# A change to a kernel

A Trainium2 kernel in raw Bass. Each change is traced through the code before it is run; then its result is given, and at the end why.

## The inputs

From the reference program:

~~~python
D_MODEL = 1024
BATCH = 1
SEQ = 512
DEPTH = 2
EPS = 1e-6
RWKV_HEADS = 8
RWKV_HEAD_DIM = 64
RWKV_DIM = RWKV_HEADS * RWKV_HEAD_DIM
DECAY_LORA = 64
AAA_LORA = 64
GATE_LORA = 160
RWKV_IN = 3 * RWKV_DIM + DECAY_LORA + AAA_LORA + GATE_LORA
GN_EPS = 64e-5
MLA_HEADS = 4
MLA_NOPE = 64
MLA_ROPE = 32
MLA_QK = MLA_NOPE + MLA_ROPE
MLA_V = 64
MLA_DIM = MLA_HEADS * MLA_V
Q_LORA = 192
KV_LORA = 128
MLA_IN = Q_LORA + KV_LORA + MLA_ROPE
ROPE_THETA = 10000.0
Q_BLOCK = 128
GMLP_GROUPS = 4
GMLP_GROUP_DIM = 64
GMLP_DIM = GMLP_GROUPS * GMLP_GROUP_DIM
CHUNK = 128
GMLP_IN = 2 * GMLP_DIM
N_IN = RWKV_IN + MLA_IN + GMLP_IN
D_MIX = RWKV_DIM + MLA_DIM + GMLP_DIM
MEM_TOKENS = 256
MEM_HEADS = 4
MEM_HEAD_DIM = 64
MEM_DIM = MEM_HEADS * MEM_HEAD_DIM
N_GROUPS = 4
EXPERTS_PER_GROUP = 8
N_EXPERTS = N_GROUPS * EXPERTS_PER_GROUP
TOP_K = 2
D_EXPERT = 512
MOE_BLOCK = 128
kernel_name = 'hybrid_rwkv7_mla_gmlp_memxattn_hmoe'
~~~

The reference program's inputs, by name, type and shape:

~~~text
x: float32 [1, 512, 1024]
mem: float32 [1, 256, 1024]
positions: int32 [1, 512]
norm_mix_g: float32 [2, 1024]
w_in: float32 [2, 1024, 2688]
shift_mu: float32 [2, 1824]
rwkv_w0: float32 [2, 512]
rwkv_w_up: float32 [2, 64, 512]
rwkv_a0: float32 [2, 512]
rwkv_a_up: float32 [2, 64, 512]
rwkv_g_up: float32 [2, 160, 512]
rwkv_k_k: float32 [2, 512]
rwkv_k_a: float32 [2, 512]
rwkv_r_k: float32 [2, 8, 64]
rwkv_ln_g: float32 [2, 512]
rwkv_ln_b: float32 [2, 512]
mla_q_norm_g: float32 [2, 192]
mla_w_uq: float32 [2, 192, 384]
mla_kv_norm_g: float32 [2, 128]
mla_w_ukv: float32 [2, 128, 512]
mla_q_g: float32 [2, 96]
mla_k_g: float32 [2, 96]
gmlp_v_norm_g: float32 [2, 256]
gmlp_ws: float32 [2, 4, 128, 128]
gmlp_b: float32 [2, 4, 128]
w_out: float32 [2, 1024, 1024]
mem_norm_g: float32 [1024]
mem_w_kv: float32 [1024, 512]
mem_k_g: float32 [64]
norm_mem_g: float32 [2, 1024]
mem_w_q: float32 [2, 1024, 256]
mem_q_g: float32 [2, 64]
mem_w_o: float32 [2, 256, 1024]
norm_ffn_g: float32 [2, 1024]
moe_w_group: float32 [2, 1024, 4]
moe_b_group: float32 [2, 4]
moe_w_expert: float32 [2, 1024, 32]
moe_b_expert: float32 [2, 32]
moe_w1: float32 [2, 32, 1024, 512]
moe_w3: float32 [2, 32, 1024, 512]
moe_w2: float32 [2, 32, 512, 1024]
~~~

## The kernel

This version passes the check below. Parts that the changes do not touch are left out, as marked.

~~~python
import numpy as np
import concourse.bass as bass
from concourse import mybir
from contextlib import ExitStack
F32 = mybir.dt.float32
I32 = mybir.dt.int32
ALU = mybir.AluOpType
ACT = mybir.ActivationFunctionType
AX = mybir.AxisListType.X
P = 128
DEPTH, SEQ, D = 2, 512, 1024
NT = SEQ // P
KD = D // P
# ... lines 14 to 18 left out
NG, NE, EPG = 4, 32, 8
DE = 512
HM = DE // P
CAP = 64
# ... lines 23 to 42 left out
class Chain:
    def __init__(self, sem):
        self.sem, self.n = sem, 0
    def on(self, eng):
        def step(ins):
            self.n += 1
            ins.then_inc(self.sem, 1)
            eng.wait_ge(self.sem, self.n)
        return step
def build(nc, xT_d, memT_d, pos_d, inv_d, colp_d, memcol_d, w_in_d, lora_d, gup_d, gup2_d, wuq_d, wukv_d, wsT_d,
          gb_d, w_out_d, wkv_d, wm_d, wr_d, br_d, we_d, out_d):
    ctx = ExitStack()
    with ctx:
# ... lines 56 to 60 left out
        def sem(name):
            stage.append(held[0].enter_context(nc.semaphore(name)))
            return stage[-1]
# ... lines 64 to 81 left out
        B = [ctx.enter_context(nc.psum_tensor(f"bank{i}", [P, 512], F32)) for i in range(8)]
        xT = sb("xT", [P, KD, SEQ])
        hT = sb("hT", [P, KD, SEQ])
        ring = sb("ring", [P, 6, 4096])
        arena = sb("arena", [P, 10880])
        ident = sb("ident", [P, P])
# ... lines 88 to 91 left out
        before = sb("before", [P, P])
# ... lines 93 to 96 left out
        scan_keep = sb("scan_keep", [P, SEQ])
        slot_iota = sb("slot_iota", [P, SEQ])
        slot0 = sb("slot0", [P, NE])
# ... lines 100 to 107 left out
        wr = sb("wr", [P, KD, NG + NE])
        brb = sb("brb", [P, NG + NE])
# ... lines 110 to 115 left out
        small = sb("small", [P, 640])
# ... lines 117 to 147 left out
        vch, ach, gch = Chain(s_vc), Chain(s_ac), Chain(s_gp)
# ... lines 149 to 152 left out
        with nc.Block() as block:
            @block.sync
            def _(eng):
# ... lines 156 to 160 left out
                eng.dma_start(small[:, 0:HALF], inv_d).then_inc(s_in, 16)
# ... lines 162 to 244 left out
            def _(eng):
# ... lines 246 to 254 left out
                eng.activation(small[:, 256:512], B[0][:, 0:MEM], ACT.Sqrt, bias=epsc[:, 0:1]).then_inc(s_mrt, 1)
# ... lines 256 to 259 left out
                for i in range(2):
                    eng.wait_ge(s_mkv, 3 + i)
                    eng.activation(memV[:, i, :], B[2 + i][:, 0:MEM], ACT.Copy).then_inc(s_mev, 1)
# ... lines 263 to 294 left out
        s_vc, s_ac, s_gp = layer_sem("dve_order_l"), layer_sem("act_order_l"), layer_sem("pool_order_l")
        vch, ach, gch = Chain(s_vc), Chain(s_ac), Chain(s_gp)
        s_par = layer_sem("params_loaded")
        s_sq, s_sqd = layer_sem("squares"), layer_sem("squares_summed")
        s_rt, s_h = layer_sem("norm_root"), layer_sem("h_ready")
# ... lines 300 to 303 left out
        s_e = [layer_sem(f"expert_weights{u}") for u in range(6)]
        with nc.Fori(0, DEPTH) as layer:
# ... lines 306 to 337 left out
            def norm_scale(eng, n0, gain):
# ... lines 339 to 341 left out
                for k in range(KD):
                    eng.scalar_tensor_tensor(out=hT[:, k, :], in0=xT[:, k, :], scalar=col(gain, k), in1=B[4][:, :],
                                             op0=ALU.mult, op1=ALU.mult).then_inc(s_h, 1)
# ... lines 345 to 390 left out
            with nc.Block() as block:
                @block.sync
                def _(eng):
# ... lines 394 to 403 left out
                    eng.dma_start(wr[:, :, :], wr_d[lay].rearrange("a p k n -> p (a k) n")).then_inc(s_par, 16)
                    eng.dma_start(brb[:, :], br_d[lay].broadcast_to([P, NG + NE])).then_inc(s_par, 16)
# ... lines 406 to 411 left out
                def _(eng):
                    a = ach.on(eng)
                    def evict(n):
# ... lines 415 to 417 left out
                        if shifted:
# ... lines 419 to 421 left out
                            eng.activation(shp[:, m % 2, 1:SEQ + 1], B[n % 4][:, :], ACT.Copy).then_inc(s_pad, 1)
                        else:
                            eng.activation(dest[j][0:w, :], B[n % 4][0:w, :], ACT.Copy).then_inc(s_pad, 1)
# ... lines 425 to 466 left out
                    for i in range(NT):
                        eng.wait_ge(s_pj, NTILE + i + 1)
                        eng.activation(gv[:, i, :], B[(NTILE + i) % 4][:, 0:256], ACT.Copy)
                        eng.activation(kr[:, i, :], B[(NTILE + i) % 4][:, 256:288], ACT.Copy).then_inc(s_pad, 1)
# ... lines 471 to 553 left out
                def _(eng):
# ... lines 555 to 589 left out
                    for n, j in enumerate(TILE_ORDER):
# ... lines 591 to 594 left out
                        for k in range(KD):
                            if n == 0:
                                eng.wait_ge(s_h, k + 1)
# ... lines 598 to 639 left out
            with nc.Block() as block:
                @block.tensor
                def _(eng):
# ... lines 643 to 656 left out
                    for n0 in (0, 2):
# ... lines 658 to 692 left out
                        for L in range(6):
                            m = level_rows(L)
                            for q in range(4):
                                if L:
                                    eng.wait_ge(s_xa, levels + 4 * (L - 1) + q + 1)
                                if L == 5:
                                    for h in range(4):
                                        last = nc.tensor.transpose(B[4 + q][:, h * P:(h + 1) * P],
                                                                   quarter(XU, q)[:, h, :], ident[:, :])
# ... lines 702 to 766 left out
                def _(eng):
                    for n0 in (0, 2):
                        if n0:
                            eng.wait_ge(s_y, n0)
                        for i in range(3 * n0, 3 * n0 + 6):
                            dst = (Vt, Bt, Kt)[i % 3][(i // 3) % 2]
                            eng.wait_ge(s_tr, i + 1)
                            eng.activation(dst, B[i % 2][:, :], ACT.Copy).then_inc(s_tc, 1)
                        for q in range(4):
                            eng.wait_ge(s_xt, 4 * n0 + q + 1)
                            eng.activation(quarter(XU, q), four(B[4 + (q + 2) % 4][:, :]),
                                           ACT.Copy).then_inc(s_xc, 1)
                        for q in range(4):
                            eng.wait_ge(s_xt, 4 * n0 + 4 + q + 1)
                            eng.activation(quarter(XL, q), four(B[4 + q][:, :]), ACT.Copy).then_inc(s_xc, 1)
                        for s in range(2):
                            eng.wait_ge(s_wb, n0 + s + 1)
                            eng.activation(flat(Wm[s]), B[s][:, :], ACT.Copy).then_inc(s_wbc, 1)
                        for s in range(2):
                            n = n0 + s
                            eng.wait_ge(s_u, n + 1)
                            eng.activation(flat(Um), B[2][:, :], ACT.Copy).then_inc(s_uc, 1)
                            if s:
                                eng.wait_ge(s_y, n)
                                eng.activation(rT[:, :, (n - 1) * P:n * P], fours(B[6][:, :]),
                                               ACT.Copy).then_inc(s_yc, 1)
                        eng.wait_ge(s_y, n0 + 2)
                        eng.activation(rT[:, :, (n0 + 1) * P:(n0 + 2) * P], fours(B[7][:, :]),
                                       ACT.Copy).then_inc(s_yc, 1)
                @block.vector
                def _(eng):
                    v = vch.on(eng)
                    k = 0
                    for n0 in (0, 2):
                        if n0:
                            eng.wait_ge(s_y, n0)
                        for s in range(2):
# ... lines 804 to 811 left out
                            v(eng.tensor_tensor(XL[s], big[s][:, :, 0, :],
                                                pair1[:, :].unsqueeze(1).to_broadcast([P, RH, P]), ALU.mult))
                            eng.tensor_tensor(XL[s], XL[s], ident[:, :].unsqueeze(1).to_broadcast([P, RH, P]),
# ... lines 815 to 819 left out
                        for L in range(6):
                            m = level_rows(L)
                            shape = [m.stop, 4, 32 >> L, 2 << L]
                            for q in range(4):
                                k += 1
                                eng.wait_ge(s_t1, k)
                                eng.tensor_tensor(odd4(quarter(T1, q)[m], L), odd4(four(B[q][m, :]), L),
                                                  lvl[m, L, :].rearrange("p (a j) -> p a j", j=2 << L)
                                                  .unsqueeze(1).to_broadcast(shape), ALU.mult).then_inc(s_tm, 1)
# ... lines 829 to 836 left out
                        for s in range(2):
# ... lines 838 to 853 left out
                            for e in range(2):
                                rows = slice(64 * e, 64 * e + 64)
                                last = eng.tensor_tensor(STb[(n + 1) % 2][rows, :, 64 * e:64 * e + 64], Stmp[rows],
                                                         fexp[rows, :, n:n + 1].to_broadcast([64, RC, RN]), ALU.mult)
                            last.then_inc(s_stc, 1)
                            if n < NT - 2:
                                v(eng.tensor_tensor(ST[:, :, :], Stmp,
                                                    fexp[:, :, n:n + 1].to_broadcast([P, RC, RN]), ALU.mult))
# ... lines 862 to 864 left out
            with nc.Block() as block:
# ... lines 866 to 885 left out
                def _(eng):
# ... lines 887 to 889 left out
                    eng.activation(small[:, 628:629], epsc[:, 0:1], ACT.Sqrt)
# ... lines 891 to 893 left out
                def _(eng):
                    v = vch.on(eng)
# ... lines 896 to 898 left out
                    for c in range(RC):
# ... lines 900 to 908 left out
                        v(eng.tensor_tensor(hT[:, c, :], X2[:, c, :], B[c][:, :], ALU.mult))
# ... lines 910 to 926 left out
            lat = small[:, 0:12]
            qk_rs = small[:, 16:48]
            g_rs = small[:, 48:64]
            mx, sm = small[:, 64:80], small[:, 80:96]
            lat_w = small[:, 100:103]
# ... lines 932 to 944 left out
            SC = float(QK) ** -0.5
            def copy_probs(eng, n):
# ... lines 947 to 950 left out
                eng.activation(PT[h % 2][:, 0:i + 1, i * P:(i + 1) * P],
                               B[2 + n % 2][:, 0:(i + 1) * P].rearrange("p (j q) -> p j q", q=P),
                               ACT.Copy).then_inc(s_pc, 1)
            def mla_out(eng, h):
                rows = slice(64 * (h % 2), 64 * (h % 2) + 64)
                eng.wait_ge(s_pv, h + 1)
                eng.activation(hT[rows, 4 + h // 2, :], B[4 + h % 2][rows, :], ACT.Copy).then_inc(s_oc, 1)
# ... lines 958 to 963 left out
            def flip_probs(eng, n):
# ... lines 965 to 967 left out
                for j in range(n % NT + 1):
                    last = nc.tensor.transpose(B[2 + n % 2][:, j * P:(j + 1) * P],
                                               Pm[n % 2][:, j * P:(j + 1) * P], ident[:, :])
                last.then_inc(s_pt, 1)
            def pv(eng, h):
# ... lines 973 to 976 left out
                for j in range(NT):
                    last = nc.tensor.matmul(B[4 + h % 2][rows, j * P:SEQ], v_sb[:, j, h * 64:(h + 1) * 64],
                                            PT[h % 2][:, j, j * P:SEQ], start=j == 0, stop=j == NT - 1)
                last.then_inc(s_pv, 1)
            with nc.Block() as block:
# ... lines 982 to 993 left out
                def _(eng):
                    g = gch.on(eng)
# ... lines 996 to 1001 left out
                    eng.tensor_tensor(wsm, wsm, mask4[:, 2:3, :].to_broadcast([P, 4, P]),
                                      ALU.mult).then_inc(s_ws, 1)
                @block.scalar
                def _(eng):
                    a = ach.on(eng)
# ... lines 1007 to 1011 left out
                    for i in range(NT):
                        eng.wait_ge(s_up, i + 1)
                        eng.wait_ge(s_l4, 1)
                        eng.activation(q_sb[:, i, :, :], B[1 + i][:, 0:384].rearrange("p (h n) -> p h n", h=HEADS),
                                       ACT.Copy, scale=lat[:, 2 * i:2 * i + 1]).then_inc(s_upc, 1)
                    for i in range(NT):
                        eng.wait_ge(s_up, 4 + i + 1)
                        src = B[(5 + i) % 8][:, :].rearrange("p (h n) -> p h n", h=HEADS)
                        eng.activation(k_sb[:, i, :, 0:NOPE], src[:, :, 0:NOPE], ACT.Copy,
                                       scale=lat[:, 2 * i + 1:2 * i + 2])
                        eng.activation(v_sb[:, i, :].rearrange("p (h n) -> p h n", h=HEADS), src[:, :, NOPE:P],
                                       ACT.Copy, scale=lat[:, 2 * i + 1:2 * i + 2]).then_inc(s_upc, 1)
# ... lines 1024 to 1027 left out
                    for z, src in enumerate((q_sb, k_sb)):
# ... lines 1029 to 1037 left out
                    for z in range(8):
                        eng.wait_ge(s_qt, z + 1)
                        dst = (qT if z < 4 else kTm)[0:QK, z % 4, :]
                        eng.activation(dst, B[z][0:QK, :], ACT.Copy,
# ... lines 1042 to 1059 left out
                def _(eng):
                    v = vch.on(eng)
                    for z, (t, c) in enumerate(((t14, 0), (cq2, 1))):
# ... lines 1063 to 1070 left out
                    cos_b = cosT[:, :, :].unsqueeze(2).to_broadcast([P, NT, HEADS, HALF])
                    sin_b = sinT[:, :, :].unsqueeze(2).to_broadcast([P, NT, HEADS, HALF])
# ... lines 1073 to 1078 left out
                    v(eng.tensor_copy(k_sb[:, :, :, NOPE:QK], kr[:, :, :].unsqueeze(2).to_broadcast(
# ... lines 1080 to 1091 left out
                    v(eng.tensor_reduce(g_rs, gsq, AX, ALU.add))
                    eng.sem_inc(s_gs, 1)
                    for z in range(2):
                        eng.wait_ge(s_r1, z + 1)
                        v(eng.tensor_reduce(qk_rs[:, 16 * z:16 * z + 16], qk_sq, AX, ALU.add))
# ... lines 1097 to 1100 left out
                    for z, t in enumerate((q_sb, k_sb)):
                        f = t.rearrange("p i h n -> p (i h) n")
                        eng.tensor_tensor(f, f, qk_rs[:, 16 * z:16 * z + 16].unsqueeze(2).to_broadcast(
                            [P, 16, QK]), ALU.mult).then_inc(s_qn, 1)
                    f = gv.rearrange("p i (g n) -> p (i g) n", n=RN)
                    eng.tensor_tensor(f, f, g_rs.unsqueeze(2).to_broadcast([P, 16, RN]), ALU.mult).then_inc(s_gn, 1)
                    n = 0
                    for h in range(HEADS):
                        for i in range(NT):
                            w = (i + 1) * P
                            eng.wait_ge(s_sc, n + 1)
                            v(eng.tensor_reduce(mx[:, n:n + 1], B[n % 2][:, 0:w], AX, ALU.max))
# ... lines 1113 to 1118 left out
                    for c in range(2):
                        eng.wait_ge(s_sp, c + 1)
                        v(eng.scalar_tensor_tensor(out=gtmp.rearrange("p (n t) -> p n t", t=P),
                                                   in0=B[6 + c][:, :].rearrange("p (n t) -> p n t", t=P),
                                                   scalar=col("gv_g", c),
                                                   in1=gbb[:, c:c + 1, :].to_broadcast([P, NT, P]),
                                                   op0=ALU.mult, op1=ALU.add))
                        v(eng.tensor_tensor(hT[:, 6 + c, :], gtmp, uT[:, c, :], ALU.mult))
                @block.tensor
                def _(eng):
# ... lines 1129 to 1149 left out
                    for z in range(8):
                        eng.wait_ge(s_qn, z // 4 + 1)
                        src = (q_sb, k_sb)[z // 4]
                        for i in range(NT):
                            last = nc.tensor.transpose(B[z][0:QK, i * P:(i + 1) * P], src[:, i, z % 4, :], ident[:, :])
# ... lines 1155 to 1167 left out
                    for h in range(HEADS):
                        for i in range(NT):
# ... lines 1170 to 1174 left out
                            nc.tensor.matmul(B[n % 2][:, w - P:w], ident[:, :], causal[:, :], start=False,
# ... lines 1176 to 1192 left out
            mxx, smx = small[:, 0:16], small[:, 16:32]
            xf = small[:, 32:48]
# ... lines 1195 to 1199 left out
            s_xf, s_xg, s_xv, s_xo = sem("x_flipped"), sem("x_flip_copied"), sem("x_pv"), sem("x_out")
            SCX = float(RN) ** -0.5
# ... lines 1202 to 1207 left out
            def expert_row(e):
                return bass.ds(layer * NE + e, 1)
# ... lines 1210 to 1212 left out
            def flip_x(eng, h):
                eng.wait_ge(s_xn, h + 1)
                if h:
                    eng.wait_ge(s_xg, 2 * h)
                for m in range(2):
                    for i in range(NT):
                        last = nc.tensor.transpose(B[4 + m][:, i * P:(i + 1) * P],
                                                   Px[h % 2][:, i, m * P:(m + 1) * P], ident[:, :])
                    last.then_inc(s_xf, 1)
            def pv_x(eng, h):
                rows = slice(64 * (h % 2), 64 * (h % 2) + 64)
                eng.wait_ge(s_xg, 2 * (h + 1))
# ... lines 1225 to 1230 left out
            def copy_x(eng, h):
                for m in range(2):
# ... lines 1233 to 1235 left out
                    eng.activation(PXT[h % 2][:, m, :], B[4 + m][:, :], ACT.Copy).then_inc(s_xg, 1)
            def out_x(eng, h):
                rows = slice(64 * (h % 2), 64 * (h % 2) + 64)
                eng.wait_ge(s_xv, h + 1)
                eng.activation(oX[rows, h // 2, :], B[6 + h % 2][rows, :], ACT.Copy).then_inc(s_xo, 1)
            def norm_x(eng, v, h):
                eng.wait_ge(s_xe, 4 * (h + 1))
                v(eng.reciprocal(smx[:, 4 * h:4 * h + 4], smx[:, 4 * h:4 * h + 4]))
                eng.tensor_tensor(Px[h % 2], Px[h % 2],
                                  smx[:, 4 * h:4 * h + 4].unsqueeze(2).to_broadcast([P, NT, MEM]),
                                  ALU.mult).then_inc(s_xn, 1)
            with nc.Block() as block:
                @block.sync
                def _(eng):
                    for j in range(3):
                        load_unit(eng, 0, j, 0, s_e[j])
                @block.tensor
                def _(eng):
                    for z in range(2):
                        eng.wait_ge(s_wo[z], 16)
                    for c in range(KD):
                        if c >= 4:
                            eng.wait_ge(s_or, c - 3)
                        for k in range(KD):
                            last = nc.tensor.matmul(B[c % 4][:, :], w_out[:, k, c * P:(c + 1) * P], hT[:, k, :],
# ... lines 1261 to 1265 left out
                    for c in range(2):
                        for k in range(KD):
                            if c == 0:
                                eng.wait_ge(s_h, KD + k + 1)
                            last = nc.tensor.matmul(B[c][:, :], wmq[:, k, c * P:(c + 1) * P], hT[:, k, :], start=k == 0,
# ... lines 1271 to 1309 left out
                def _(eng):
                    a = ach.on(eng)
# ... lines 1312 to 1337 left out
                def _(eng):
                    v = vch.on(eng)
# ... lines 1340 to 1357 left out
                    for h in range(HEADS):
                        eng.wait_ge(s_xs, h + 1)
                        for z in range(2):
                            last = eng.tensor_reduce(mxx[:, 4 * h + 2 * z:4 * h + 2 * z + 2],
                                                     B[2 * (h % 2) + z][:, :].rearrange("p (i m) -> p i m", i=2),
                                                     AX, ALU.max)
# ... lines 1364 to 1372 left out
            GE = 4
            GS = GE * CAP
            selg = [arena[:, 4096 + 1024 * z:5120 + 1024 * z].rearrange("p (i s) -> p i s", i=NT) for z in range(2)]
            xgg = [hT[:, 4 * z:4 * z + 4, :].rearrange("p c t -> p (c t)").rearrange("p (k s) -> p k s", k=KD)
                   for z in range(2)]
            hr = [arena[:, 6144 + 512 * u:6656 + 512 * u] for u in range(2)]
            sg = [arena[:, 7168 + 256 * u:7424 + 256 * u].rearrange("p (m s) -> p m s", m=HM) for u in range(2)]
            hid = [arena[:, 7680 + 256 * u:7936 + 256 * u].rearrange("p (m s) -> p m s", m=HM) for u in range(2)]
# ... lines 1381 to 1386 stand in the diff
                                    for z in range(5)]
            rankm = arena[:, 10512:10656].rearrange("p (e i) -> p e i", i=NT)
            rank = arena[:, 10656:10784].rearrange("p (i n) -> p i n", i=NT)
            gmax, gsum, m1, m2, ratio, gate1, gate2, idx, slot = [small[:, 4 * z:4 * z + 4] for z in range(9)]
            eg, goh, gt = [small[:, 64 + 16 * z:80 + 16 * z].rearrange("p (i n) -> p i n", i=NT) for z in range(3)]
            gates = em
            cntf = small[:, 128:160]
            slots_i = [smalli[:, 4 * k:4 * k + 4] for k in range(2)]
            MORE = 2 * SEQ // CAP
# ... lines 1396 to 1402 stand in the diff
            s_sel, s_g, s_ua = sem("selection"), sem("gathered"), sem("up_half_done")
            s_xg, s_mu, s_hr, s_th = sem("tokens_ready"), sem("up_done"), sem("up_copied"), sem("up_flipped")
            s_sg, s_hd, s_dn, s_ys = sem("silu_done"), sem("hidden_ready"), sem("down_done"), sem("rows_ready")
            s_yo = [sem(f"rows_written{u}") for u in range(2)]
            s_cb, s_cf = sem("combined"), sem("combine_flipped")
            def bc(ap, n):
                return ap.unsqueeze(2).to_broadcast([P, NT, n])
            def row(ap, n):
                return ap.unsqueeze(1).to_broadcast([P, NT, n])
            with nc.Block() as block:
                @block.sync
                def _(eng):
                    for j in range(3):
                        load_unit(eng, 1, j, 1, s_e[3 + j])
# ... lines 1417 to 1430 stand in the diff
                            kk = 4 * (z % 2) + k
                            last = nc.tensor.transpose(B[3 + z % 4][:, k * P:(k + 1) * P],
                                                       hT[:, kk, (z // 2) * P:(z // 2 + 1) * P], ident[:, :])
                        last.then_inc(s_ht, 1)
                    eng.wait_ge(s_rt2, 1)
                    for i in range(NT):
                        for j in range(i):
                            nc.tensor.matmul(B[1][:, i * NE:(i + 1) * NE], ones[:, :], M[:, j, :], start=j == 0,
                                             stop=False)
                        nc.tensor.matmul(B[1][:, i * NE:(i + 1) * NE], before[:, :], M[:, i, :], start=i == 0,
                                         stop=True)
                    for i in range(NT):
                        last = nc.tensor.matmul(B[2][:, 0:NE], ones[:, :], M[:, i, :], start=i == 0,
                                                stop=i == NT - 1)
                    last.then_inc(s_rk, 1)
# ... lines 1446 to 1451 stand in the diff
                                       ACT.Copy).then_inc(s_htc, 1)
                    eng.wait_ge(s_gd, 1)
                    eng.activation(eg, eg, ACT.Exp).then_inc(s_ge2, 1)
                    eng.wait_ge(s_ed, 1)
                    eng.activation(ratio, ratio, ACT.Exp).then_inc(s_ee, 1)
                @block.vector
                def _(eng):
# ... lines 1459 to 1465 stand in the diff
                        v(eng.tensor_tensor(out, src, bc(best, n), ALU.is_ge))
                        v(eng.scalar_tensor_tensor(out=t, in0=out, scalar=-1000.0, in1=row(slot_iota[:, 0:n], n),
                                                   op0=ALU.mult, op1=ALU.add))
                        v(eng.tensor_reduce(idx, t, AX, ALU.min))
                        v(eng.tensor_tensor(out, t, bc(idx, n), ALU.is_equal))
                    first_max(lg[:, :, 0:NG], NG, gmax, goh, gt)
                    v(eng.tensor_tensor(eg, lg[:, :, 0:NG], bc(gmax, NG), ALU.subtract))
                    eng.sem_inc(s_gd, 1)
                    v(eng.tensor_scalar(gt, goh, BIG, -BIG, ALU.mult, ALU.add))
                    v(eng.tensor_tensor(em.rearrange("p i (g n) -> p i g n", g=NG),
                                        lg[:, :, NG:NG + NE].rearrange("p i (g n) -> p i g n", g=NG),
                                        gt.unsqueeze(3).to_broadcast([P, NT, NG, EPG]), ALU.add))
                    first_max(em, NE, m1, oh1, tmp)
                    v(eng.scalar_tensor_tensor(out=em, in0=oh1, scalar=-2 * BIG, in1=em, op0=ALU.mult, op1=ALU.add))
                    first_max(em, NE, m2, oh2, tmp)
                    v(eng.tensor_tensor(M, oh1, oh2, ALU.add))
                    eng.sem_inc(s_rt2, 1)
                    v(eng.tensor_tensor(ratio, m2, m1, ALU.subtract))
                    eng.sem_inc(s_ed, 1)
                    eng.wait_ge(s_ge2, 1)
                    v(eng.tensor_reduce(gsum, eg, AX, ALU.add))
                    eng.wait_ge(s_ee, 1)
                    v(eng.scalar_tensor_tensor(out=gate1, in0=ratio, scalar=1.0, in1=gsum, op0=ALU.add, op1=ALU.mult))
                    v(eng.reciprocal(gate1, gate1))
                    v(eng.tensor_tensor(gate2, gate1, ratio, ALU.mult))
                    eng.wait_ge(s_rk, 1)
                    v(eng.tensor_scalar(tmp, M, 1e5, -1e5, ALU.mult, ALU.add))
# ... lines 1493 to 1528 stand in the diff
                        last = nc.tensor.matmul(B[0][CAP * half:CAP * half + CAP, :], sel0[:, i, :],
                                                htok[:, i, 512 * half:512 * half + 512], start=i == 0,
                                                stop=i == NT - 1)
                return last
            def pe_flip(bank, src):
                for j in range(4):
                    last = nc.tensor.transpose(bank[:, j * P:(j + 1) * P], src[:, j * P:(j + 1) * P], ident[:, :])
                return last
            def pe_up0():
                for k in range(KD):
                    o = (k % 4) * P + (k // 4) * CAP
                    for j in range(2):
                        last = nc.tensor.matmul(B[3][CAP * j:CAP * j + CAP, :], xg0[:, o:o + CAP], up_w(0, j, k),
# ... lines 1542 to 1549 left out
            def pe_up_half(u, x, half, bank):
                for k in range(4 * half, 4 * half + 4):
                    for j in range(2):
                        last = nc.tensor.matmul(bank[CAP * j:CAP * j + CAP, :], x[:, k, :], up_w(u, j, k),
                                                start=k == 0, stop=k == KD - 1)
                return last
            def pe_down(u, bank):
                for m in range(HM):
                    for half in range(2):
                        last = nc.tensor.matmul(bank[CAP * half:CAP * half + CAP, :], hid[u][:, m, :],
# ... lines 1560 to 1563 left out
            def store_rows(eng, u, e):
                for half in range(2):
                    eng.dma_start(ys_d[bass.ds(e * CAP, CAP), 512 * half:512 * half + 512],
                                  ysb[u][CAP * half:CAP * half + CAP, :]).then_inc(s_yo[u], 16)
            def select(eng, z, ranks):
                return eng.tensor_tensor(selg[z].rearrange("p i (e s) -> p i e s", e=GE),
                                         slot_iota[:, 0:CAP].unsqueeze(1).unsqueeze(1).to_broadcast([P, NT, GE, CAP]),
                                         ranks.rearrange("p e i -> p i e").unsqueeze(3).to_broadcast([P, NT, GE, CAP]),
                                         ALU.is_equal)
            GROUPS = NE // GE
            b_up, b_flip, b_down, b_gather = B[0:2], B[2:4], B[4:6], B[6:8]
            def xg_out(z, part):
                return xgg[z][:, 2 * part:2 * part + 2, :].rearrange("p k s -> p (k s)")
            with nc.Block() as block:
                @block.sync
                def _(eng):
                    eng.sem_inc(s_yo[0], 32)
                    eng.sem_inc(s_yo[1], 32)
                    def turn(g, u, more):
                        z = u % 2
                        if more:
                            eng.wait_ge(s_ua, GE * g + (u + 1))
                            load_unit(eng, z, 0, GE * g + (u + 2), s_e[3 * z])
                            eng.wait_ge(s_mu, GE * g + (u + 1))
                            load_unit(eng, z, 1, GE * g + (u + 2), s_e[3 * z + 1])
                            eng.wait_ge(s_dn, GE * g + (u + 1))
                            load_unit(eng, z, 2, GE * g + (u + 2), s_e[3 * z + 2])
                        eng.wait_ge(s_ys, GE * g + (u + 3))
                        store_rows(eng, z, GE * g + u)
                    with eng.Fori(0, GROUPS - 1) as g:
                        for u in range(GE):
                            turn(g, u, True)
                    for u in range(GE):
                        turn(GROUPS - 1, u, u < GE - 2)
                    for z in range(2):
# ... lines 1599 to 1620 stand in the diff
                            if u >= 2:
                                eng.wait_ge(s_xg, GE * g + (GE + u - 1))
                            pe_gather_k(1 - z, 2 * u, b_gather[u % 2])
                        eng.wait_ge(s_hr, GE * g + (u + 1))
                        pe_flip(b_flip[w], hr[w]).then_inc(s_th, 1)
                        if more:
                            pe_gather_k(1 - z, 2 * u + 1, b_gather[u % 2]).then_inc(s_g, 1)
                        eng.wait_ge(s_e[3 * w + 2], 32 * g + 16 * (u // 2 + 1))
# ... lines 1629 to 1641 stand in the diff
                        w = u % 2
                        eng.wait_ge(s_mu, GE * g + (u + 1))
                        eng.activation(hr[w], b_up[w][:, :], ACT.Copy).then_inc(s_hr, 1)
                        eng.wait_ge(s_th, GE * g + (u + 1))
                        eng.activation(sg[w], up_half(b_flip[w], 0), ACT.Silu).then_inc(s_sg, 1)
                    with eng.Fori(0, GROUPS) as g:
                        eng.activation(small[:, 628:629], epsc[:, 2:3], ACT.Silu)
                        for u in range(GE):
                            turn(g, u)
                @block.vector
                def _(eng):
                    eng.sem_inc(s_ys, 2)
                    select(eng, 0, rankm[:, 0:GE, :]).then_inc(s_sel, 1)
                    select(eng, 1, rankm[:, GE:2 * GE, :]).then_inc(s_sel, 1)
# ... lines 1656 to 1661 stand in the diff
                        eng.wait_ge(s_yo[w], 64 * g + 32 * (u // 2 + 1))
                        eng.tensor_copy(ysb[w], b_down[w][:, :]).then_inc(s_ys, 1)
                    def turn(g, z, u, more):
                        w = u % 2
                        eng.wait_ge(s_sg, GE * g + (u + 1))
                        eng.tensor_tensor(hid[w], sg[w], up_half(b_flip[w], 1), ALU.mult).then_inc(s_hd, 1)
                        if more:
                            eng.wait_ge(s_g, GE * g + (GE + u + 1))
                            eng.tensor_copy(xg_out(1 - z, u), b_gather[u % 2][:, :]).then_inc(s_xg, 1)
                            if u == 0:
                                select(eng, z, rankm[:, bass.ds(GE * (g + 2), GE), :]).then_inc(s_sel, 1)
                        rows_out(g, u)
                    with eng.Fori(0, GROUPS // 2 - 1) as gg:
                        for z in range(2):
                            for u in range(GE):
                                turn(2 * gg + z, z, u, True)
                    for z in range(2):
                        for u in range(GE):
                            turn(GROUPS - 2 + z, z, u, z == 0)
            o_sem = {x: sem("more_" + x) for x in ("w", "sel", "g", "xr", "tx", "xg", "up", "hr", "th", "sg", "hid",
                                                   "dn", "ys", "sp", "spt", "spc", "add")}
            n_more = nc.values_load(more_n, min_val=0, max_val=MORE - 1)
            with nc.If(n_more > 0):
                with nc.Fori(0, n_more) as j:
                    e = nc.values_load(smalli[0:1, bass.ds(16 + j, 1)], min_val=0, max_val=NE - 1)
                    b = nc.values_load(smalli[0:1, bass.ds(32 + j, 1)], min_val=1, max_val=SEQ // CAP - 1)
                    with nc.Block() as block:
# ... lines 1689 to 1694 left out
                        def _(eng):
# ... lines 1696 to 1710 left out
                            for k in range(KD):
                                rows = slice(CAP * (k // 4), CAP * (k // 4) + CAP)
                                nc.tensor.matmul(B[k][:, :], ysb[0][rows, (k % 4) * P:(k % 4 + 1) * P],
                                                 spread[rows, :], start=True,
                                                 stop=True).then_inc(o_sem["add"], 1)
                        @block.scalar
                        def _(eng):
                            eng.wait_ge(o_sem["g"], 1)
                            eng.activation(xr0, B[0][:, :], ACT.Copy).then_inc(o_sem["xr"], 1)
                            eng.wait_ge(o_sem["up"], 1)
                            eng.activation(hr[0], B[3][:, :], ACT.Copy).then_inc(o_sem["hr"], 1)
# ... lines 1722 to 1724 left out
                            eng.activation(spread, B[1][:, :], ACT.Copy).then_inc(o_sem["spc"], 1)
                        @block.vector
                        def _(eng):
                            eng.tensor_tensor(
                                sel0,
                                slot_iota[:, bass.ds(b * CAP, CAP)].unsqueeze(1).to_broadcast([P, NT, CAP]),
                                rankm[:, bass.ds(e, 1), :].rearrange("p a i -> p (a i)").unsqueeze(2)
                                .to_broadcast([P, NT, CAP]), ALU.is_equal).then_inc(o_sem["sel"], 1)
                            eng.wait_ge(o_sem["sel"], 1)
                            for half in range(2):
                                last = eng.tensor_tensor(
                                    hr[1].rearrange("p (i a s) -> p i a s", i=NT, a=2)[:, :, half, :], sel0,
                                    gates[:, :, bass.ds(e, 1)].to_broadcast([P, NT, CAP]), ALU.mult)
# ... lines 1738 to 1745 left out
                                eng.wait_ge(o_sem["add"], k + 1)
# ... lines 1747 to 1757 left out
            with nc.Block() as block:
                @block.gpsimd
                def _(eng):
                    for i in range(NT):
                        for k in range(2):
                            eng.indirect_dma_start(out=yg[k][i], out_offset=None, in_=ys_d,
                                                   in_offset=bass.IndirectOffsetOnAxis(ap=slots_i[k][:, i:i + 1],
                                                                                       axis=0)).then_inc(s_ygs[i], 16)
                @block.vector
                def _(eng):
                    v = vch.on(eng)
                    for i in range(NT):
                        eng.wait_ge(s_ygs[i], 32 * layer + 32)
                        v(eng.tensor_scalar(yg[0][i], yg[0][i], gate1[:, i:i + 1], None, ALU.mult))
                        eng.scalar_tensor_tensor(out=yg[0][i], in0=yg[1][i], scalar=gate2[:, i:i + 1], in1=yg[0][i],
# ... lines 1773 to 1777 left out
                def _(eng):
                    for i in range(NT):
                        eng.wait_ge(s_cb, i + 1)
                        for half in range(2):
                            for k in range(4):
                                kk = 4 * half + k
                                last = nc.tensor.transpose(B[2 * i + half][:, k * P:(k + 1) * P],
                                                           yg[0][i][:, kk * P:(kk + 1) * P], ident[:, :])
# ... lines 1786 to 1795 left out
def pack(inputs):
    c = np.ascontiguousarray
    L = DEPTH
# ... lines 1799 to 1819 left out
    wr = np.concatenate([i["moe_w_group"], i["moe_w_expert"]], 2).reshape(L, 8, P, NG + NE).transpose(0, 2, 1, 3)
# ... lines 1821 to 1828 left out
    up = np.stack([rows(i[f"moe_w{j}"].reshape(L * NE, D, DE)).reshape(L * NE, P, 2, 2048) for j in (1, 3)], 3)
    down = rows(i["moe_w2"].reshape(L * NE, DE, D))
    we = np.concatenate([up.reshape(L * NE, P, 2, 4096), down[:, :, None]], 2)
    out = {
        "xT": i["x"][0].T.reshape(KD, P, SEQ).transpose(1, 0, 2),
# ... lines 1834 to 1841 left out
        "wr": wr,
# ... lines 1843 to 1846 left out
def kernel(**inputs):
# ... lines 1848 to 1854 left out
    out = nc.dram_tensor("out_xT", (P, KD, SEQ), F32, kind="ExternalOutput").ap()
# ... lines 1856 to 1858 left out
    return np.ascontiguousarray(got.transpose(1, 0, 2).reshape(D, SEQ).T)[None]
~~~

## The check

Each version is built for the chip and then run in the instruction-level simulator with its race detector on. The run must end, and the outputs must be finite and agree with the reference within bounds. A version can fail by a data race, a semaphore race, a deadlock, NaN or inf, wrong values, a read of memory that it has not written, or a refusal by the build. The simulator fills memory that was never written with NaN and refuses most reads of bytes that still belong to an earlier tile. The race detector takes semaphore waits and drains, with what follows from them, as order. Queue order serves between TensorE's matmuls and transposes, except in the row-tile case below; on another engine it does not order a compute instruction's write after an earlier compute instruction's read, whatever the distance. It also counts as data races, when nothing orders them, two engines on one PSUM bank and 32-partition quadrant, reads included; two matmuls from different row tiles of one tiling mode into one bank and quadrant; and two Pool instructions in which different Q7 cores both read or both write the same 16 partitions, the cores being counted from each operand's start partition. A wait on an engine's compute instruction covers its earlier compute instructions. Most reads of SBUF or PSUM bytes last written under another tensor's name are refused, padding included.

## Change 1, to the kernel above

~~~diff
--- before.py
+++ after.py
@@ -1381,6 +1381,7 @@
             ysb = [arena[:, 8192 + 512 * u:8704 + 512 * u] for u in range(2)]
             sel0 = arena[:, 4096:4352].rearrange("p (i s) -> p i s", i=NT)
             xr0 = arena[:, 9216:9728]
+            lgT = arena[0:36, 9216:9728]
             xg0, spread = hT[:, 0, :], hT[:, 1, :]
             lg = arena[:, 9728:9872].rearrange("p (i n) -> p i n", i=NT)
             em, oh1, oh2, M, tmp = [arena[:, 9872 + 128 * z:10000 + 128 * z].rearrange("p (i n) -> p i n", i=NT)
@@ -1396,7 +1397,8 @@
             more_e, more_b, more_n = smalli[0:1, 16:16 + MORE], smalli[0:1, 32:32 + MORE], smalli[0:1, 48:49]
             more_x, more_cum = cntf[0:1, :], small[0:1, 160:192]
             more_f, more_s = small[0:1, 192:192 + MORE], small[0:1, 208:208 + MORE]
-            more_t = arena[0:1, 4096:4096 + MORE * NE].rearrange("p (j e) -> p j e", e=NE)
+            more_t = arena[0:1, 9216:9216 + MORE * NE].rearrange("p (j e) -> p j e", e=NE)
+            s_lt, s_ltc = sem("logits_by_expert"), sem("logits_copied")
             s_lg, s_ht, s_htc = sem("logits"), sem("h_flipped"), sem("h_token_major")
             s_gd, s_ge2, s_rt2, s_rk = sem("group_logits"), sem("group_exps"), sem("chosen"), sem("ranks")
             s_ed, s_ee = sem("expert_difference"), sem("expert_ratio")
@@ -1417,14 +1419,17 @@
                 @block.tensor
                 def _(eng):
                     norm_spread(eng, 2)
-                    for i in range(NT):
-                        for k in range(KD):
-                            if i == 0:
-                                eng.wait_ge(s_h, 2 * KD + k + 1)
-                            last = nc.tensor.matmul(B[0][:, i * 36:(i + 1) * 36], hT[:, k, i * P:(i + 1) * P],
-                                                    wr[:, k, :], start=k == 0, stop=k == KD - 1)
-                    last.then_inc(s_lg, 1)
+                    for k in range(KD):
+                        eng.wait_ge(s_h, 2 * KD + k + 1)
+                        last = nc.tensor.matmul(B[0][0:36, :], wr[:, k, :], hT[:, k, :], start=k == 0, stop=k == KD - 1)
+                    last.then_inc(s_lt, 1)
                     for z in range(2 * NT):
+                        if z == 2:
+                            eng.wait_ge(s_ltc, 1)
+                            for i in range(NT):
+                                last = nc.tensor.transpose(B[7][:, i * 36:(i + 1) * 36], lgT[:, i * P:(i + 1) * P],
+                                                           ident[0:36, 0:36])
+                            last.then_inc(s_lg, 1)
                         if z >= 4:
                             eng.wait_ge(s_htc, z - 3)
                         for k in range(4):
@@ -1446,6 +1451,8 @@
                 @block.scalar
                 def _(eng):
                     norm_root(eng, 2)
+                    eng.wait_ge(s_lt, 1)
+                    eng.activation(lgT, B[0][0:36, :], ACT.Copy).then_inc(s_ltc, 1)
                     for z in range(2 * NT):
                         eng.wait_ge(s_ht, z + 1)
                         eng.activation(htok[:, z // 2, 512 * (z % 2):512 * (z % 2) + 512], B[3 + z % 4][:, :],
@@ -1459,7 +1466,7 @@
                     v = vch.on(eng)
                     norm_scale(eng, 2, "g_ffn")
                     eng.wait_ge(s_lg, 1)
-                    v(eng.tensor_tensor(lg, B[0][:, 0:144].rearrange("p (i n) -> p i n", i=NT), row(brb[:, :], 36),
+                    v(eng.tensor_tensor(lg, B[7][:, 0:144].rearrange("p (i n) -> p i n", i=NT), row(brb[:, :], 36),
                                         ALU.add))
                     def first_max(src, n, best, out, t):
                         v(eng.tensor_reduce(best, src, AX, ALU.max))
@@ -1493,36 +1500,6 @@
                     v(eng.tensor_copy(rank, B[1][:, 0:128].rearrange("p (i n) -> p i n", i=NT)))
                     v(eng.tensor_tensor(rankm[:, 0:NE, :].rearrange("p e i -> p i e"), rank, tmp, ALU.add))
                     v(eng.memset(rankm[:, NE:NE + GE, :], -1e5))
-                    v(eng.tensor_tensor(gates, oh1, bc(gate1, NE), ALU.mult))
-                    v(eng.tensor_tensor(tmp, oh2, bc(gate2, NE), ALU.mult))
-                    v(eng.tensor_tensor(gates, gates, tmp, ALU.add))
-                    for k, (oh, gate) in enumerate(((oh1, gate1), (oh2, gate2))):
-                        v(eng.tensor_tensor(tmp, rank, oh, ALU.mult))
-                        v(eng.tensor_reduce(slot, tmp, AX, ALU.add))
-                        v(eng.tensor_scalar(idx, slot, float(CAP), None, ALU.is_lt))
-                        v(eng.tensor_tensor(gate, gate, idx, ALU.mult))
-                        v(eng.tensor_tensor(tmp, oh, row(slot0[:, :], NE), ALU.mult))
-                        v(eng.tensor_reduce(idx, tmp, AX, ALU.add))
-                        v(eng.scalar_tensor_tensor(out=slot, in0=slot, scalar=float(CAP - 1), in1=idx,
-                                                   op0=ALU.min, op1=ALU.add))
-                        v(eng.tensor_copy(slots_i[k], slot))
-                    v(eng.memset(more_x, 0.0))
-                    for b in range(1, SEQ // CAP):
-                        v(eng.scalar_tensor_tensor(out=more_x, in0=B[2][0:1, 0:NE], scalar=float(b * CAP), in1=more_x,
-                                                   op0=ALU.is_gt, op1=ALU.add))
-                    v(eng.tensor_tensor_scan(more_cum, scan_keep[0:1, 1:1 + NE], more_x, 0.0, ALU.mult, ALU.add))
-                    v(eng.tensor_copy(more_n, more_cum[:, NE - 1:NE]))
-                    v(eng.tensor_tensor(more_t, slot_iota[0:1, 0:MORE].unsqueeze(2).to_broadcast([1, MORE, NE]),
-                                        more_cum.unsqueeze(1).to_broadcast([1, MORE, NE]), ALU.is_ge))
-                    v(eng.tensor_reduce(more_f, more_t, AX, ALU.add))
-                    v(eng.tensor_scalar(more_f, more_f, float(NE - 1), None, ALU.min))
-                    v(eng.tensor_copy(more_e, more_f))
-                    v(eng.tensor_tensor(more_t, more_t, more_x.unsqueeze(1).to_broadcast([1, MORE, NE]), ALU.mult))
-                    v(eng.tensor_reduce(more_s, more_t, AX, ALU.add))
-                    v(eng.scalar_tensor_tensor(out=more_f, in0=more_s, scalar=-1.0, in1=slot_iota[0:1, 1:1 + MORE],
-                                               op0=ALU.mult, op1=ALU.add))
-                    v(eng.tensor_scalar(more_f, more_f, float(SEQ // CAP - 1), None, ALU.min))
-                    v(eng.tensor_copy(more_b, more_f))
             def pe_gather0():
                 for i in range(NT):
                     for half in range(2):
@@ -1599,22 +1576,24 @@
                         eng.wait_ge(s_yo[z], 32 * (NE // 2 + 1))
                 @block.tensor
                 def _(eng):
-                    eng.wait_ge(s_sel, 1)
-                    for part in range(GE):
+                    def gather_part(part):
                         if part >= 2:
                             eng.wait_ge(s_xg, part - 1)
                         for k in (2 * part, 2 * part + 1):
                             last = pe_gather_k(0, k, b_gather[part % 2])
                         last.then_inc(s_g, 1)
-                    def turn(g, z, u, more):
+                    def tokens(z, u):
+                        return xgg[z][:, :, CAP * u:CAP * u + CAP]
+                    def first_half(g, z, u):
                         w = u % 2
-                        x = xgg[z][:, :, CAP * u:CAP * u + CAP]
+                        eng.wait_ge(s_e[3 * w], 32 * g + 16 * (u // 2 + 1))
+                        pe_up_half(w, tokens(z, u), 0, b_up[w]).then_inc(s_ua, 1)
+                    def turn(g, z, u, more, last):
+                        w = u % 2
                         if u == 0:
                             eng.wait_ge(s_xg, GE * g + GE)
-                        eng.wait_ge(s_e[3 * w], 32 * g + 16 * (u // 2 + 1))
-                        pe_up_half(w, x, 0, b_up[w]).then_inc(s_ua, 1)
                         eng.wait_ge(s_e[3 * w + 1], 32 * g + 16 * (u // 2 + 1))
-                        pe_up_half(w, x, 1, b_up[w]).then_inc(s_mu, 1)
+                        pe_up_half(w, tokens(z, u), 1, b_up[w]).then_inc(s_mu, 1)
                         if more:
                             if u == 0:
                                 eng.wait_ge(s_sel, g + 2)
@@ -1629,13 +1608,25 @@
                         eng.wait_ge(s_ys, GE * g + (u + 1))
                         eng.wait_ge(s_hd, GE * g + (u + 1))
                         pe_down(w, b_down[w]).then_inc(s_dn, 1)
+                        if u < GE - 1:
+                            first_half(g, z, u + 1)
+                        elif not last:
+                            eng.wait_ge(s_xg, GE * g + 2 * GE)
+                            first_half(g + 1, 1 - z, 0)
+                    eng.wait_ge(s_sel, 1)
+                    gather_part(0)
+                    gather_part(1)
+                    eng.wait_ge(s_xg, 2)
+                    first_half(0, 0, 0)
+                    gather_part(2)
+                    gather_part(3)
                     with eng.Fori(0, GROUPS // 2 - 1) as gg:
                         for z in range(2):
                             for u in range(GE):
-                                turn(2 * gg + z, z, u, True)
+                                turn(2 * gg + z, z, u, True, False)
                     for z in range(2):
                         for u in range(GE):
-                            turn(GROUPS - 2 + z, z, u, z == 0)
+                            turn(GROUPS - 2 + z, z, u, z == 0, z == 1)
                 @block.scalar
                 def _(eng):
                     def turn(g, u):
@@ -1656,6 +1647,37 @@
                     for part in range(GE):
                         eng.wait_ge(s_g, part + 1)
                         eng.tensor_copy(xg_out(0, part), b_gather[part % 2][:, :]).then_inc(s_xg, 1)
+                    v = vch.on(eng)
+                    v(eng.tensor_tensor(gates, oh1, bc(gate1, NE), ALU.mult))
+                    v(eng.tensor_tensor(tmp, oh2, bc(gate2, NE), ALU.mult))
+                    v(eng.tensor_tensor(gates, gates, tmp, ALU.add))
+                    for k, (oh, gate) in enumerate(((oh1, gate1), (oh2, gate2))):
+                        v(eng.tensor_tensor(tmp, rank, oh, ALU.mult))
+                        v(eng.tensor_reduce(slot, tmp, AX, ALU.add))
+                        v(eng.tensor_scalar(idx, slot, float(CAP), None, ALU.is_lt))
+                        v(eng.tensor_tensor(gate, gate, idx, ALU.mult))
+                        v(eng.tensor_tensor(tmp, oh, row(slot0[:, :], NE), ALU.mult))
+                        v(eng.tensor_reduce(idx, tmp, AX, ALU.add))
+                        v(eng.scalar_tensor_tensor(out=slot, in0=slot, scalar=float(CAP - 1), in1=idx,
+                                                   op0=ALU.min, op1=ALU.add))
+                        v(eng.tensor_copy(slots_i[k], slot))
+                    v(eng.memset(more_x, 0.0))
+                    for b in range(1, SEQ // CAP):
+                        v(eng.scalar_tensor_tensor(out=more_x, in0=B[2][0:1, 0:NE], scalar=float(b * CAP), in1=more_x,
+                                                   op0=ALU.is_gt, op1=ALU.add))
+                    v(eng.tensor_tensor_scan(more_cum, scan_keep[0:1, 1:1 + NE], more_x, 0.0, ALU.mult, ALU.add))
+                    v(eng.tensor_copy(more_n, more_cum[:, NE - 1:NE]))
+                    v(eng.tensor_tensor(more_t, slot_iota[0:1, 0:MORE].unsqueeze(2).to_broadcast([1, MORE, NE]),
+                                        more_cum.unsqueeze(1).to_broadcast([1, MORE, NE]), ALU.is_ge))
+                    v(eng.tensor_reduce(more_f, more_t, AX, ALU.add))
+                    v(eng.tensor_scalar(more_f, more_f, float(NE - 1), None, ALU.min))
+                    v(eng.tensor_copy(more_e, more_f))
+                    v(eng.tensor_tensor(more_t, more_t, more_x.unsqueeze(1).to_broadcast([1, MORE, NE]), ALU.mult))
+                    v(eng.tensor_reduce(more_s, more_t, AX, ALU.add))
+                    v(eng.scalar_tensor_tensor(out=more_f, in0=more_s, scalar=-1.0, in1=slot_iota[0:1, 1:1 + MORE],
+                                               op0=ALU.mult, op1=ALU.add))
+                    v(eng.tensor_scalar(more_f, more_f, float(SEQ // CAP - 1), None, ALU.min))
+                    v(eng.tensor_copy(more_b, more_f))
                     def rows_out(g, u):
                         w = u % 2
                         eng.wait_ge(s_dn, GE * g + (u + 1))
~~~

### Trace

1. Hunks in order.
   - H1 adds `lgT = arena[0:36, 9216:9728]`, the same columns as `xr0`.
   - H2 moves `more_t` from arena 4096 to 9216 and adds semaphores `s_lt` and `s_ltc`.
   - H3 replaces the logits matmuls by eight matmuls into `B[0][0:36, :]`, then, at z == 2, four transposes into `B[7]`.
   - H4 adds the ScalarE copy `B[0]` to `lgT`.
   - H5 makes VectorE read the logits from `B[7]`.
   - H6 removes the gates, slots and overflow-list arithmetic from the routing block.
   - H7 restructures the TensorE expert loop: `gather_part`, `first_half`, and `turn` without its own first half.
   - H8 puts the removed arithmetic in the expert block's VectorE stream, after the four initial `xg_out` copies.

2. H3 shapes. `wr[:, k, :]` is [128, 36] stationary and `hT[:, k, :]` is [128, 512] moving, so the output is [36, 512], one full bank of fp32. k = 0 waits `s_h` 2*8+1 = 17 and k = 7 waits 24, which together cover all of `norm_scale`. `last.then_inc(s_lt, 1)` sits on the k = 7 matmul. Each transpose takes `lgT[:, i*128:(i+1)*128]`, [36, 128], with a 36 by 36 identity, and gives [128, 36] at `B[7]` columns 36i to 36i+35. The last column is 143, and the reader takes 0:144. The shapes agree.

3. Can H3 and H4 wait on each other? TensorE: the k loop, z = 0 into B[3], z = 1 into B[4], then `eng.wait_ge(s_ltc, 1)`. ScalarE: `norm_root`, wait `s_lt` 1, copy, increment `s_ltc`, and only then the `s_ht` loop. Nothing ScalarE needs before `s_ltc` comes after that wait. z = 1 writes B[4], read by `norm_scale` until `s_h` 24, already waited. The transposes use B[3] to B[6], so B[7] is separate. VectorE reads B[7] after `s_lg`, on the last transpose. No cycle, and no bank shared without a wait in the printed lines.

4. Arena ranges. `lgT` is 9216 to 9727, while `ysb[1]` ends at 9216 and `lg` begins at 9728. `more_t` has MORE = 2*512/64 = 16, times 32 = 512 columns: 9216 to 9727, partition 0. In the expert block `selg` spans 4096 to 6144, which the new place avoids. `lgT` belongs to the previous block, and `xr0` is written in the overflow block after the list is built. `em` to `tmp` span 9872 to 10512, `rankm` 10512 to 10656 and `rank` 10656 to 10784. `hr`, `sg`, `hid` and `ysb` end at 9216. No SBUF overlap appears with the moved arithmetic.

5. H7 semaphores. Prologue: `gather_part(0)` and `gather_part(1)` raise `s_g` to 2; VectorE copies both and raises `s_xg` to 2. `first_half(0, 0, 0)` waits `s_xg` 2 and `s_e[0]` 16, but reads only k 0 to 3, which parts 0 and 1 filled. `gather_part(2)` waits `s_xg` 1 and part 3 waits 2, both satisfied. In turn (0,0) `s_xg` 4 gates the second half.
   Middle trip g = 3, u = 1: after `pe_down`, `first_half(3, z, 2)` waits `s_e[0]` at 96+32 = 128. `b_up[0]` was read by the `hr` copy of u = 0, covered by the `s_hr` wait of that turn.
   At u = 3, `s_xg` must reach 4g+8. VectorE's fourth copy of that trip needs `s_g` 4g+8, incremented before `pe_down`, so it is reached.
   Last trip g = 7, u = 3 has `last` true and issues nothing. `s_ua` still gets one increment per unit, in unit order, so the loader's `s_ua` waits stay in step.

6. H8's inputs: does everything the moved arithmetic reads still hold its value? It reads `oh1`, `oh2`, `gate1`, `gate2` and `rank`, which the rest of the expert block does not overwrite in the printed lines. It also reads a PSUM operand: `in0=B[2][0:1, 0:NE]`, seven times for b = 1 to 7. Those counts were put there in the routing block by `nc.tensor.matmul(B[2][:, 0:NE], ones[:, :], M[:, i, :], ...)`. The expert block assigns `b_up, b_flip, b_down, b_gather = B[0:2], B[2:4], B[4:6], B[6:8]`, so `b_flip[0]` is B[2].

7. Who writes B[2], and after what? For g = 0, u = 0, w = 0, TensorE executes: wait `s_xg` 4; wait `s_e[1]` 16; second up half, `s_mu` 1; wait `s_sel` 2 (both initial `select` calls gave it); first gather; wait `s_hr` 1; `pe_flip(b_flip[w], hr[w])`, which writes all of B[2][:, 0:512]. `s_hr` comes from ScalarE's copy of `b_up[0]` after `s_mu` 1. So the last VectorE event ordered before the flip is the fourth `xg_out` copy, at `s_xg` 4.

8. VectorE after that fourth copy runs three gate operations, then 2*8 = 16 chained operations for the slots, the memset, and only then the seven reads of B[2]. Those increment the chain semaphore `s_vc`, which no TensorE or ScalarE line here waits on. Does a later wait close it? `s_ys` 1 and `s_hd` 1 stand before `pe_down`, behind the flip. The wait `s_ys` 1 is also met by `eng.sem_inc(s_ys, 2)`. `s_hd` 1 would follow the moved block, but `hid` itself waits `s_sg`, which needs the flip. Nothing orders flip (0,0) against the seven reads.

9. Consequences. The read touches partition 0 of B[2], quadrant 0; the transposes write quadrants 0 to 3 of the same bank. That is a bank conflict between TensorE and VectorE as well as a write onto bytes still to be read. By the Trainium skill's PSUM page, any two of the engines on one bank and quadrant must be semaphore-guarded, and the hardware does not arbitrate. If the flip lands first, `more_x` counts from transposed activations instead of the expert totals and the overflow list is wrong, but that is a consequence of the same missing order.

10. Other PSUM in the moved block: none besides B[2]. The chain count continues in trace order, with `v = vch.on(eng)` on the same counter, and later blocks trace after it, so their waits stay consistent. `slots_i` and `more_n` are read in later blocks, past the block end.

11. Weighing: H1 to H5 and H7 close. The moved reads of `B[2][0:1, 0:NE]` stand beside the first `pe_flip` into `b_flip[0]` with no ordering in either direction on any schedule. Wrong overflow lists need the flip to win in time or to overlap the reads, so they rank below. The forecast is a data race on PSUM bank 2 between VectorE and TensorE in the first expert turn.

Verdict before the run: it fails with a data race (chance of passing: 4 in 100).

### Result

The version failed with a data race.

~~~text
PsumBankConflict: PSUM bank conflict (core 0): DVE READ(bank2) and the earlier PE WRITE(bank2) both use PSUM bank 2, partitions 0-31, and nothing orders them: the earlier instruction is PE instruction #1644 and engine DVE is only synchronized with PE instructions through #1628.
Prior Instruction I-4413 :  PE Matmult out=[dt.float32@bank2_set+384:[[512, 128], [1, 128]]] in=[dt.float32@ident_set:[[128, 128], [1, 128]], dt.float32@arena_set+6528:[[10880, 128], [1, 128]]] start_tensor_calc=True stop_tensor_calc=True is_transpose=True tile_size=(128, 128) tile_position=(0, 0)  update:S[up_flipped]++1
Current Instruction I-5174 : DVE TensorScalarPtr wait:S[dve_order_l]>=164 out=[dt.float32@small_set+128:[[640, 1], [1, 32]]] in=[dt.float32@bank2_set:[[512, 1], [1, 32]], 64, dt.float32@small_set+128:[[640, 1], [1, 32]]] op0=AluOpType.is_gt reverse0=False op1=AluOpType.add reverse1=False apply_transpose=False is_tensor_scalar_addr=False is_scalar_tensor_tensor=True is_tensor_tensor_scan=False negate_second_output=False  update:S[dve_order_l]++1
~~~

## Why change 1 failed

Another version passed the same check. Against the failing version:

~~~diff
--- before.py
+++ after.py
@@ -1395,7 +1395,7 @@
             slots_i = [smalli[:, 4 * k:4 * k + 4] for k in range(2)]
             MORE = 2 * SEQ // CAP
             more_e, more_b, more_n = smalli[0:1, 16:16 + MORE], smalli[0:1, 32:32 + MORE], smalli[0:1, 48:49]
-            more_x, more_cum = cntf[0:1, :], small[0:1, 160:192]
+            more_x, more_cum, more_c = cntf[0:1, :], small[0:1, 160:192], small[0:1, 224:256]
             more_f, more_s = small[0:1, 192:192 + MORE], small[0:1, 208:208 + MORE]
             more_t = arena[0:1, 9216:9216 + MORE * NE].rearrange("p (j e) -> p j e", e=NE)
             s_lt, s_ltc = sem("logits_by_expert"), sem("logits_copied")
@@ -1497,6 +1497,7 @@
                     v(eng.tensor_tensor(gate2, gate1, ratio, ALU.mult))
                     eng.wait_ge(s_rk, 1)
                     v(eng.tensor_scalar(tmp, M, 1e5, -1e5, ALU.mult, ALU.add))
+                    v(eng.tensor_copy(more_c, B[2][0:1, 0:NE]))
                     v(eng.tensor_copy(rank, B[1][:, 0:128].rearrange("p (i n) -> p i n", i=NT)))
                     v(eng.tensor_tensor(rankm[:, 0:NE, :].rearrange("p e i -> p i e"), rank, tmp, ALU.add))
                     v(eng.memset(rankm[:, NE:NE + GE, :], -1e5))
@@ -1663,7 +1664,7 @@
                         v(eng.tensor_copy(slots_i[k], slot))
                     v(eng.memset(more_x, 0.0))
                     for b in range(1, SEQ // CAP):
-                        v(eng.scalar_tensor_tensor(out=more_x, in0=B[2][0:1, 0:NE], scalar=float(b * CAP), in1=more_x,
+                        v(eng.scalar_tensor_tensor(out=more_x, in0=more_c, scalar=float(b * CAP), in1=more_x,
                                                    op0=ALU.is_gt, op1=ALU.add))
                     v(eng.tensor_tensor_scan(more_cum, scan_keep[0:1, 1:1 + NE], more_x, 0.0, ALU.mult, ALU.add))
                     v(eng.tensor_copy(more_n, more_cum[:, NE - 1:NE]))
~~~

The seven overflow-count reads, `in0=B[2][0:1, 0:NE]`, were moved into the expert block, where `b_flip` is `B[2:4]` and so `b_flip[0]` is bank 2. TensorE's `pe_flip(b_flip[w], hr[w])` at g = 0, u = 0 waits only on `s_xg` 4, weights, `s_sel` 2 and `s_hr` 1. VectorE's last contribution to those is its fourth `xg_out` copy. After it VectorE runs 3 gate, 16 slot and 1 memset instructions before the reads, with no wait on TensorE.

The message matches: scalar 64 is b = 1, the first read. I-4413 updates `up_flipped`, reads arena 6528 = 6144 + 384 and writes `bank2_set+384`, the last of four transposes. It is very likely turn (0,0): u = 2 would need `s_hd` 1, which comes later on VectorE.

In the first kernel the reads stood in the routing block, after `eng.wait_ge(s_rk, 1)`, with the block's end before any flip.

The repair copies the counts to `more_c` there, and the seven reads use `more_c`. It cures the fault.

The deciding rule is the PSUM page's, repeated by the message: two engines on one bank and quadrant must be ordered. A chip would be harmed: collision error 1004 or wrong reads if simultaneous, overwritten counts if the flip came first (not run).

The trace in hindsight. The forecast was right, by the right cause. Steps 6 to 8 decided it: B[2] is `b_flip[0]`, and nothing VectorE signals after the fourth `xg_out` copy gates the first flip. Recounted: 3 + 2*8 + 1 = 20 instructions before seven reads, `s_g` and `s_xg` at 4g + 8, and 96 + 32 = 128 all hold. 

Step 9 left open which access comes first; the message shows the TensorE write as the earlier one, so the counts were already overwritten in the simulated run. The trace named no second fault. Steps 3 and 6 closed on printed lines only, with some helpers that both blocks call left out; the passing version, which keeps those changes, supports both closures.

To carry over. When arithmetic that reads PSUM is moved past a block boundary, list each bank it still reads, look for aliases such as `b_flip = B[2:4]` in the new block, and find a wait that orders the reads before the first new write.
